# A change to a kernel

A Trainium2 kernel in Tile. Each change is traced through the code before it is run; then its result is given, and at the end why.

## The inputs

From the reference program:

~~~python
D_MODEL = 2048
BATCH = 1
SEQ = 512
DEPTH = 1
DEC_BATCH = 8
DEC_SEQ = 1
PAST_LEN = 256
PAGE_SIZE = 128
M_HEADS = 4
M_DK = 128
M_DV = 256
F_HEADS = 8
F_DH = 128
D_FF = 5632
CONV_W = 3
CHUNK = 128
Q_BLOCK = 128
NORM_EPS = 1e-6
M_QK = M_HEADS * M_DK
M_V = M_HEADS * M_DV
F_W = F_HEADS * F_DH
SPLIT_SIZES = (M_QK, M_QK, M_V, M_V, M_HEADS, M_HEADS, F_W, F_W, F_W, F_HEADS, D_MODEL, D_MODEL)
SPLIT_POINTS = tuple(sum(SPLIT_SIZES[:i + 1]) for i in range(len(SPLIT_SIZES) - 1))
P_IN = sum(SPLIT_SIZES)
IDX_M_FORGET = 5
IDX_F_FORGET = 9
kernel_name = 'hybrid_mlstm_fox_convffn_adaln_step'
~~~

The reference program's inputs, by name, type and shape:

~~~text
x_prompt: float32 [1, 512, 2048]
x_sample: float32 [8, 1, 2048]
c_prompt: float32 [1, 2048]
c_sample: float32 [8, 2048]
cache_k: float32 [1, 20, 128, 8, 128]
cache_v: float32 [1, 20, 128, 8, 128]
cache_logf: float32 [1, 20, 128, 8]
page_table: int32 [8, 2]
state_C: float32 [1, 8, 4, 256, 128]
state_n: float32 [1, 8, 4, 128]
state_m: float32 [1, 8, 4]
state_conv: float32 [1, 8, 2, 5632]
w_ada: float32 [1, 2048, 12288]
b_ada: float32 [1, 12288]
norm1_w: float32 [1, 2048]
w_in: float32 [1, 2048, 10256]
b_in: float32 [1, 10256]
m_hnorm_w: float32 [1, 1024]
f_qnorm_w: float32 [1, 128]
f_knorm_w: float32 [1, 128]
w_proj_a: float32 [1, 1024, 2048]
w_proj_b: float32 [1, 1024, 2048]
w_out: float32 [1, 2048, 2048]
norm2_w: float32 [1, 2048]
w_ffn_in: float32 [1, 2048, 11264]
conv_w: float32 [1, 3, 5632]
conv_b: float32 [1, 5632]
w_ffn_out: float32 [1, 5632, 2048]
~~~

## The kernel

This version passes the check below. Parts that the changes do not touch are left out, as marked.

~~~python
from contextlib import ExitStack
import numpy as np
import concourse.bass as bass
import concourse.tile as tile
from concourse import mybir
from concourse._compat import with_exitstack
from concourse.masks import make_identity
F32 = mybir.dt.float32
F32R = mybir.dt.float32r
BF16 = mybir.dt.bfloat16
I32 = mybir.dt.int32
AF = mybir.ActivationFunctionType
ALU = mybir.AluOpType
AX = mybir.AxisListType
P = 128
DM = 2048
KC = DM // P
SEQ = 512
NS = 8
N = SEQ + NS
HN = N // 2
# ... lines 22 to 34 left out
C_ADA = 0
# ... lines 36 to 51 left out
def tile_hybrid_step(ctx: ExitStack, tc: tile.TileContext, I, O):
    nc = tc.nc
    S, V, G, T = nc.scalar, nc.vector, nc.gpsimd, nc.tensor
    cp = ctx.enter_context(tc.tile_pool(name="cp", bufs=1))
    cm = tc.alloc_tile_pool(name="cm", bufs=1, side="right")
    wp = ctx.enter_context(tc.tile_pool(name="wp", bufs=2))
    hp = ctx.enter_context(tc.tile_pool(name="hp", bufs=2 * KC))
    sp = ctx.enter_context(tc.tile_pool(name="sp", bufs=33))
    tp = ctx.enter_context(tc.tile_pool(name="tp", bufs=4))
    pa = ctx.enter_context(tc.tile_pool(name="pa", bufs=2, space=bass.MemoryType.PSUM))
    pm = ctx.enter_context(tc.tile_pool(name="pm", bufs=4, space=bass.MemoryType.PSUM))
# ... lines 63 to 73 left out
    def pt(name, dt=F32):
        return sp.tile([P, 528], dt, tag="p", name=nm(name), bufs=8)
    def tiny(name):
        return tp.tile([P, 32], F32, tag="tiny", name=nm(name), bufs=12)
    def mm_ps(name):
        return pm.tile([P, 512], F32, tag="mm", name=nm(name))
    def acc_ps(name):
        return pa.tile([P, 2, 512], F32, tag="acc", name=nm(name))
    def dram(shape, name):
        return dp.tile(shape, F32, tag=nm(name), name=nm(name))
    def log_exp():
# ... lines 85 to 89 left out
    cs = const([P, KC, 32], "cs")
# ... lines 91 to 106 left out
    G.affine_select(mask_m, mask_m, pattern=[[1, P]], compare_op=ALU.is_ge, fill=NEG,
                    base=0, channel_multiplier=-1)
    mask_f = mconst([P, P], "mask_f", BF16)
    G.memset(mask_f, 0.0)
    G.affine_select(mask_f, mask_f, pattern=[[-1, P]], compare_op=ALU.is_ge, fill=NEG,
                    base=0, channel_multiplier=1)
# ... lines 113 to 125 left out
        return wp.tile([P, 1024], F32, tag="raw", name=nm("raw"), bufs=8)
    def wraw(src):
        raw = raw_tile()
        with tc.high_priority():
            nc.sync.dma_start(raw[:, :src.shape[1]], src)
        return raw
# ... lines 132 to 135 left out
        wh, wl = ((more[0] if more and turn[0] % 3 == 0 else wp).tile([P, 1024], F32R, tag=t, name=nm(t))
                  for t in ("wh", "wl"))
# ... lines 138 to 143 left out
    def wsplit(src, raw=None):
        with tc.high_priority():
            return wtwo([raw or wraw(src)], src.shape[1])
    def on(f, *a):
        return lambda: f(*a)
# ... lines 149 to 162 left out
    def dense(src, xs, name, raw=None):
        acc = acc_ps(name)
# ... lines 165 to 183 left out
            hi = hp.tile([P, 528], F32R, tag="hl", name=nm(name + "h"))
            lo = hp.tile([P, 528], F32R, tag="hl", name=nm(name + "l"))
# ... lines 186 to 196 left out
    class Pair:
# ... lines 198 to 218 left out
        def split(self, n):
            src = {1: (0, 0), 2: (0, 1), 4: (1, 1), 5: 1, 6: 2, 3: 4, 7: 3}[n]
            whole = None if isinstance(src, int) or self.early == 1 else self.s[src]
# ... lines 222 to 261 left out
    def run_pairs(units, early, late, start=None):
        loads = {2: {1: ((0, 0),), 2: ((1, 0), (1, 1)), 5: ((0, 1),)},
                 1: {1: ((0, 0),), 3: ((1, 0), (1, 1)), 5: ((0, 1),)}}[early]
        for t in range(-early if start is None else start, 7 * len(units) + 5):
            u, r = divmod(t, 7)
            now, nxt = (units[v] if 0 <= v < len(units) else None for v in (u, u + 1))
            if 0 <= u - 1 < len(units):
                units[u - 1].after(r + 7)
            if now:
                if r > 0:
                    now.take(now.order[r - 1])
                now.ahead(r)
            if nxt:
                if r in loads and now:
                    nxt.load(*loads[r])
                if r >= 7 - early:
                    nxt.ahead(r - 7)
            if t in late:
                late[t]()
            if now:
                now.product(now.order[r])
# ... lines 283 to 286 left out
        for ps, a, b in parts:
# ... lines 288 to 310 left out
        ps = [mm_ps("ms") for _ in range(2)]
# ... lines 312 to 322 left out
        ps = mm_ps(name)
        T.matmul(ps, sel[:, i:i + 1].to_broadcast([P, P]), rows[:, :SEQ], start=True, stop=True)
        return ps
    ada = const([P, 96, 9], "ada")
    def ada_mm(ps, steps, pinned):
        for g, (k, w, first, last) in enumerate(steps):
            ins = T.matmul(ps[32 * g:32 * g + 32, :], cs[:, k, :], w, start=first, stop=last, tile_position=(0, 32 * g))
            if pinned and g == 0:
                tc.keep_in_program_order(ins)
    def ada_out(ps, n):
        sb = cm.tile([P, 512], F32, tag="ads", name=nm("ads"))
        tc.keep_in_program_order(S.copy(sb[:, :n * P], ps[:, :n * P]))
        return sb
    def ada_turn(sb, n):
        p2 = mm_ps("adq")
        for j in range(n):
            T.transpose(p2[:, j * P:(j + 1) * P], sb[:, j * P:(j + 1) * P], ident)
        return p2[:, :n * P].rearrange("p (j g i) -> p j g i", j=n, g=4)
    def wide(c, n):
        return sv[:, c:c + n].unsqueeze(2).to_broadcast([P, n, 9])
    def ada_add_one(c0, n, ncol):
        dst = ada[:, c0:c0 + n, :]
        V.tensor_scalar(dst, dst, 1.0, None, op0=ALU.add)
        V.tensor_tensor(dst, dst, wide(ncol, n), op=ALU.mult)
    class First:
# ... lines 348 to 352 left out
        def load(self, end=KC):
            while self.todo:
# ... lines 355 to 363 left out
                for which in (SC1, SH1):
                    raw = (hp, sp)[tag == "s"].tile([P, 528], F32, tag=tag, name=nm("ar"))
# ... lines 366 to 370 left out
        def part(self, c0, n, s):
            w = n * P
            if s == 0:
                self.ps = mm_ps("adp")
# ... lines 375 to 382 left out
        def finish(self, c0, n):
            t = ada_turn(ada_out(self.ps, n), n)
            for i, which in enumerate((SC1, SH1)):
                d0 = which * 16 + c0
                dst = ada[:, d0:d0 + n, :]
# ... lines 388 to 395 left out
    def ada_steps(which):
        box = []
        col0 = which * DM
        def part(k):
            if k == 0:
                box.append(mm_ps("adp"))
            raw = [[wraw(I["w_ada"][i * P:(i + 1) * P, col0 + e * 1024:col0 + (e + 1) * 1024]) for e in range(2)]
# ... lines 403 to 408 left out
        def last():
            t = ada_turn(box[1], 4)
            c0 = which * 16
            dst = ada[:, c0:c0 + 16, :].rearrange("p (g j) i -> p j g i", g=4)
            bias = wide(C_ADA + c0, 16).rearrange("p (g j) i -> p j g i", g=4)
# ... lines 414 to 418 left out
    SH1, SC1, G1, SH2, SC2, G2 = range(6)
# ... lines 420 to 425 left out
    def scaled(dst, src, c, sc, halves=(0, 1)):
        a = sc * 16 + c
        c0, c1 = halves[0] * HN, min(SEQ, halves[-1] * HN + HN)
# ... lines 429 to 437 left out
    def load_group():
        if groups:
            c0, j0, m = groups.pop(0)
            raw = raw_tile()
# ... lines 442 to 444 left out
    for _ in range(4):
# ... lines 446 to 466 left out
    for i, (c0, n) in enumerate(phases):
# ... lines 468 to 471 left out
        for j in range(NPRE):
# ... lines 473 to 479 left out
            acc = acc_ps("pre")
# ... lines 481 to 486 left out
            acc = acc[:, :, :HN]
# ... lines 488 to 508 left out
    tc.keep_in_program_order(G.iota(io, pattern=[[0, 1]], base=0, channel_multiplier=1))
# ... lines 510 to 513 left out
    V.tensor_scalar(ptf, ptf, float(P), iof, op0=ALU.mult, op1=ALU.add)
# ... lines 515 to 519 left out
        V.tensor_scalar(t, ptf, 2.0, float(e), op0=ALU.mult, op1=ALU.add)
# ... lines 521 to 524 left out
        return G.indirect_dma_start(dst, None, src, bass.IndirectOffsetOnAxis(ap=idx, axis=0))
# ... lines 526 to 529 left out
    acc, gt, _ = w_in("gates")
    S.activation(z2(gt), acc, AF.Identity, bias=col(C_BG))
# ... lines 532 to 562 left out
        ps = mm_ps("ltp")
# ... lines 564 to 580 left out
        mm, m = cm[cur][:MH, :SEQ], cm[1 - cur][:MH, :SEQ]
# ... lines 582 to 585 left out
        S.activation(m, m, AF.Exp, scale=-1.0)
# ... lines 587 to 591 left out
        ps = mm_ps("aTp")
# ... lines 593 to 597 left out
        V.tensor_tensor(msr, igs, lfm, op=ALU.subtract)
        V.tensor_tensor(msr, msr, m0, op=ALU.max)
        V.tensor_tensor(msr, msr, lfm, op=ALU.add)
# ... lines 601 to 607 left out
        ps = mm_ps("scb")
# ... lines 609 to 617 left out
    def m_proj(kind):
        acc, t, n = w_in("m" + kind)
# ... lines 620 to 648 left out
        ps = mm_ps("ST")
# ... lines 650 to 661 left out
        ps = mm_ps("qkt")
# ... lines 663 to 687 left out
    def m_values(H, jj):
        ps = mm_ps("vtp")
# ... lines 690 to 696 left out
        S.copy(v3[:, :, :256], ps.rearrange("p (j c) -> p j c", j=2))
# ... lines 698 to 701 left out
        else:
            H.vr.append(halves_r(ps[:, :256], 256, 2))
    def m_states(H):
# ... lines 705 to 710 left out
        for bg_ in range(2):
            b0 = bg_ * 4
            qk_b = []
            for w in range(2):
                t = pt("qkb")
                nc.sync.dma_start(t[:, :512].rearrange("p (b d) -> p b d", b=4),
                                  dq[hh, b0:b0 + 4, w].partition_broadcast(P))
                qk_b.append(t[:, :512].rearrange("p (b d) -> p b d", b=4))
            for e in range(2):
                c0 = pt("c0")
                c3 = c0[:, :512].rearrange("p (b d) -> p b d", b=4)
                nc.sync.dma_start(c3, I["state_C"][hh, e, :, b0:b0 + 4, :])
                tmp = pt("tmp")
# ... lines 724 to 731 left out
    def m_den(H):
        psd = mm_ps("den")
        for j in range(NB - 1):
            for i, d in enumerate(H.dts[j]):
# ... lines 736 to 742 left out
        V.tensor_tensor(rd, rd, pse, op=ALU.max)
        V.reciprocal(rd, rd)
    def m_num(H, e):
        psn = mm_ps("num")
# ... lines 747 to 752 left out
        H.hm.append(t)
        if e == 1:
            H.dts = H.rd = H.vr = None
    def m_keys(H):
        ps = mm_ps("ktp")
# ... lines 758 to 762 left out
    def m_state(H):
        ps = mm_ps("Cp")
# ... lines 765 to 767 left out
        S.copy(cpo[:, :257], ps[:, :257])
        G.dma_start(O["Cp"][H.i], cpo[:, :257])
        H.kt = H.vt = None
    def m_tokens(H):
# ... lines 772 to 779 left out
        sq = [pt("sq") for _ in range(2)]
# ... lines 781 to 784 left out
    def m_out(H):
        r = rsqrt(sums_r(H.sq), 1.0 / 256)
        for e in range(2):
# ... lines 788 to 791 left out
            ya.append(split(sp, "s", t, "ya"))
        if H.i == MH - 1:
            G.dma_start(O["ns"], nso)
    def three(ps, w, x, first, last):
        for i, (a, b) in enumerate(((w[0], x[0]), (w[0], x[1]), (w[1], x[0]))):
            T.matmul(ps, a, b, start=(first and i == 0), stop=(last and i == 2))
    for hh in range(MH):
# ... lines 799 to 802 left out
        bg += [None, on(m_decay, H), on(m_rows, H), None, None, None]
        bg += [on(m_scores, H, j) for j in range(NB)] + [on(m_dots, H)]
        H.v = [m_proj("v"), m_proj("v")]
        bg += [None, on(m_values, H, 0), on(m_values, H, 1), on(m_states, H), None, on(m_den, H), None, on(m_bound, H),
               on(m_keys, H), None, None, None, on(m_num, H, 0), None, on(m_num, H, 1), None, on(m_state, H)]
        H.o = [m_proj("o"), m_proj("o")]
        bg += [None] * 12 + [on(m_tokens, H)] + [None] * 6 + [on(m_out, H)]
    dmg = dram([KC, P, N], "dmg")
    def w_gate(j, which):
        i = 1 + 24 + 24 + which * KC + j
        acc = dense(I["w_in"][i], h, "gate")
        sg = st("sgm")
        S.activation(z2(sg), acc, AF.Sigmoid, bias=col(C_BIN + i - 1))
# ... lines 816 to 819 left out
    while bg:
        sgs.append(w_gate(len(sgs), 0))
# ... lines 822 to 827 left out
    def h_sums(i):
        u = [pt("hu") for _ in range(2)]
        for t, c in zip(u, (i, 8 + i)):
            V.tensor_tensor(t[:, :N], h[c][0][:, :N].bitcast(F32), h[c][1][:, :N].bitcast(F32), op=ALU.add)
        b11, b12, b21, b22 = (t[:, o:o + HN] for t in u for o in (0, HN))
        V.tensor_tensor(b11, b11, b12, op=ALU.subtract)
        V.tensor_tensor(b12, b22, b12, op=ALU.subtract)
        V.scalar_tensor_tensor(b22, b22, -1.0, b11, op0=ALU.mult, op1=ALU.subtract)
        V.scalar_tensor_tensor(b21, b22, -1.0, b21, op0=ALU.mult, op1=ALU.subtract)
        for n, f in ((5, b11), (6, b22), (7, b12), (4, b21)):
            t = st("hf", F32R) if n in (5, 6) else pt("hf", F32R)
            hX[n][i] = hi, lo = parts_of(t)
            S.copy(hi, f)
# ... lines 841 to 846 left out
    class GatePair(Pair):
        def __init__(self, gates, order):
            self.gates = gates
            super().__init__([I["w_in"][49 + g] for g in gates], hX, order, 1)
        def temp(self, name):
            return pt(name)
# ... lines 853 to 858 left out
        def out(self, e):
            g = self.gates[e]
            parts = (self.tt[:, :HN], self.tg[:, :HN]) if e == 0 else (self.tg[:, HN:N], self.tt[:, HN:N])
            for z, t in enumerate(parts):
# ... lines 863 to 865 left out
                G.dma_start((dmg[g] if g < KC else dsg[g - KC])[:, o], t)
        def after(self, r):
# ... lines 868 to 870 left out
            if r == 7:
                S.activation(self.tg[:, HN:N], self.x, AF.Sigmoid, bias=b[1], scale=-1.0)
                self.pa = []
                for g in self.gates:
                    self.pa.append(pt("pao") if g < KC else None)
                    if g < KC:
                        nc.sync.dma_start(self.pa[-1][:, :N], dmg[g])
            if r == 8:
                S.activation(self.tt[:, HN:N], self.tt[:, HN:N], AF.Sigmoid, bias=b[1], scale=-1.0)
                S.activation(self.tt[:, :HN], self.tt[:, :HN], AF.Sigmoid, bias=b[0])
                S.activation(self.tg[:, :HN], self.tg[:, :HN], AF.Sigmoid, bias=b[0])
# ... lines 882 to 887 left out
    class ValuePair(GatePair):
        def __init__(self, heads):
            self.heads = heads
            self.chunks = [25 + 3 * hh + 2 for hh in heads]
            Pair.__init__(self, [I["w_in"][i] for i in self.chunks], hX, ORDER, 1)
        def out(self, e):
            hh = self.heads[e]
            parts = (self.tt[:, :HN], self.tg[:, :HN]) if e == 0 else (self.tg[:, HN:N], self.tt[:, HN:N])
            for z, t in enumerate(parts):
# ... lines 897 to 899 left out
        def after(self, r):
# ... lines 901 to 903 left out
            if r == 7:
                S.activation(self.tg[:, HN:N], self.x, AF.Identity, bias=b[1], scale=-1.0)
            if r == 8:
                S.activation(self.tt[:, HN:N], self.tt[:, HN:N], AF.Identity, bias=b[1], scale=-1.0)
                S.activation(self.tt[:, :HN], self.tt[:, :HN], AF.Identity, bias=b[0])
                S.activation(self.tg[:, :HN], self.tg[:, :HN], AF.Identity, bias=b[0])
# ... lines 910 to 915 left out
    units = [GatePair(gates[2 * i:2 * i + 2], ORDER if i else ORDER1) for i in range(len(gates) // 2)]
    units[2:2] = [ValuePair((2 * i, 2 * i + 1)) for i in range(FH // 2)]
    early = {}
    for j in range(KC):
        if j == KC - 3:
            early = {c: wraw(I["w_pa"][c]) for c in range(j, KC)}
        if j == KC - 2:
            units[0].load((0, 0), (1, 0))
        if j == KC - 1:
            units[0].load((1, 1), (0, 1))
        acc = dense(I["w_pa"][j], ya, "pa", raw=early.pop(j, None))
        if j == KC - 1:
            with tc.high_priority():
                units[0].split(1)
                units[0].total(1)
                units[0].total(2)
        if j < NG:
            t = sgs[j]
            V.tensor_tensor(z2(t), acc, z2(t), op=ALU.mult)
        else:
            t = pt("pao")
            S.copy(z2(t), acc)
        G.dma_start(dmg[j], t[:, :N])
# ... lines 939 to 944 left out
    T, V, S = (Ordered(tc, e) for e in (T, V, S))
# ... lines 946 to 950 left out
    run_pairs(units, 1, {}, 0)
    hX = units = t = None
    T, V, S = nc.tensor, nc.vector, nc.scalar
# ... lines 954 to 961 left out
    psb = mm_ps("sbias")
# ... lines 963 to 980 left out
    def f_norm(t, nw, out):
        parts = sums_r(out.sq)
        r, u = st("rr"), pt("rt")
        for ps, a, b in parts:
            S.activation(r[:, a:b], ps, AF.Ln, scale=1.0 / DK, bias=eps)
        S.activation(r[:, :N], r[:, :N], AF.Exp, scale=-0.5)
        S.activation(u[:, :N], r[:, :N], AF.Square, scale=(0.5 / DK) ** 0.5)
        for ps, a, b in parts:
# ... lines 989 to 996 left out
    def f_norm_q(H):
        if H.i == 0:
            log_exp()
# ... lines 1000 to 1002 left out
    def f_square(H, t):
        sq = pt("sq")
        S.activation(sq[:, :N], t[:, :N], AF.Square)
        H.sq = parts_r(sq, V)
    def f_values(H):
        ps = mm_ps("vtp")
# ... lines 1009 to 1012 left out
        S.copy(H.last[:, :P], ps[:, 3 * P:])
    def f_forget(H):
        psb = spread(R["nF"], H.i, "nFb")
        H.nf = st("nfb")
        S.copy(H.nf[:, :SEQ], psb)
    def f_scores(H, i):
        n = (i + 1) * P
        ps = mm_ps("fS")
# ... lines 1021 to 1029 left out
        S.activation(s[:, :n], s[:, :n], AF.Exp, bias=sm[:, 0:1], accum_out=sm[:, 1:2])
        V.reciprocal(sm[:, 1:2], sm[:, 1:2])
        V.tensor_scalar(s[:, :n], s[:, :n], sm[:, 1:2], None, op0=ALU.mult)
        H.p.append(s)
        if i == NB - 1:
            H.q = H.k = H.v = H.qr = H.kr = H.nf = None
    def f_turn(H, j):
        w = SEQ - j * P
        ps = mm_ps("fPT")
# ... lines 1039 to 1041 left out
        H.pt[j] = split(sp, "s", ps, "fp", w)
        if j == 1:
            S.copy(H.last[:, P:2 * P], ps[:, w:w + P])
    def f_attend(H, j):
        if j == 0:
            H.y = mm_ps("fy")
        o = slice(j * P, (j + 1) * P)
        if j < NB - 1:
            three(H.y[:, j * P:], [t[:, o] for t in H.vt], [t[:, :SEQ - j * P] for t in H.pt.pop(j)], j == 0, False)
# ... lines 1051 to 1053 left out
        yf.append(st("yf"))
        S.copy(yf[-1][:, :SEQ], H.y)
        H.vt = H.last = H.y = None
    def f_proj(H, i):
        wi[0] = 25 + 3 * H.i + i
        acc, t, n = w_in("fi")
        S.activation(z2(t), acc, AF.Identity, bias=col(C_BIN + n - 1))
# ... lines 1061 to 1067 left out
    def s_rows(e):
        ps = mm_ps("qSt")
        T.transpose(ps[:32, :P], qS[:, e].rearrange("p b h -> p (b h)"), ident)
        qrow = pt("qrow")
        V.tensor_copy(qrow[:32, :P], ps[:32, :P])
        nc.sync.dma_start(dqf[e].rearrange("b (h d) -> (b h) d", h=4), qrow[:32, :P])
    def s_load(i):
        e, b = divmod(i, NS)
        qb = pt("qb")
        nc.sync.dma_start(qb[:, :512], dqf[e, b].partition_broadcast(P))
        kps = [pt("kp") for _ in range(NPG)]
        W.k[i] = qb, kps
        for g, kp in enumerate(kps):
            gather(kp[:, :512], I["cache_k"], idx_h[e][:, b * NPG + g:b * NPG + g + 1])
    def s_scores(i):
        e, b = divmod(i, NS)
        qb, kps = W.k.pop(i)
        v = Ordered(tc, nc.vector)
        for g, kp in enumerate(kps):
# ... lines 1087 to 1090 left out
        V.tensor_tensor(sc, sc, sbias, op=ALU.add)
    def s_softmax():
        pqk = pt("pqk")[:, :64]
        V.tensor_tensor(pqk.rearrange("p (b e h) -> p e b h", b=NS, e=2), qS, kS, op=ALU.mult)
        ps = mm_ps("sS")
# ... lines 1096 to 1101 left out
        S.activation(pp[:64, :257], ps[:64, :257], AF.Exp, bias=sm[:64, 0:1], accum_out=sm[:64, 1:2])
        V.reciprocal(sm[:64, 1:2], sm[:64, 1:2])
        V.tensor_scalar(pp[:64, :257], pp[:64, :257], sm[:64, 1:2], None, op0=ALU.mult)
    def s_weights():
        ps = mm_ps("sPT")
# ... lines 1107 to 1116 left out
    def s_gather(i):
        e, g, b = i // 8 % 2, i // 4 % 2, i // 16 * 4 + i % 4
        W.v[i] = (pt if i // 4 % 2 else st)("vp")
        gather(W.v[i][:, :512], I["cache_v"], idx_h[e][:, b * NPG + g:b * NPG + g + 1])
    def s_attend(n):
        g = n % 2
        if g == 0:
            W.o = mm_ps("sO")
        for b4 in range(4):
            T.matmul(W.o[32 * b4:32 * b4 + 32, :], W.pz[:, g, n // 4 * 4 + b4, :], W.v.pop(n * 4 + b4)[:, :512],
                     start=(g == 0), stop=(g == NPG - 1), tile_position=(0, 32 * b4))
        if g == 1:
            W.ob = pt("ob")
            S.copy(W.ob[:, :512], W.o)
    def s_heads(i):
        bg4, e = divmod(i, 2)
        ob = W.ob
        ps = mm_ps("sOT")
# ... lines 1135 to 1142 left out
    def at(chunk, k, f, *a):
        plan.setdefault(chunk * KC + k, []).append(on(f, *a))
    heads = []
    for hh in range(FH):
        H = Head()
        H.i, H.p, H.pt = hh, [], {}
        heads.append(H)
# ... lines 1150 to 1162 left out
    for e, c in enumerate((7, 15)):
# ... lines 1164 to 1192 left out
    bg += [on(run, plan[i]) if i in plan else None for i in range(max(plan) + 1)]
# ... lines 1194 to 1201 left out
    mg = [None] * KC
    calls[:] = 0, 0, 1
    def fetch_gate(j):
        mg[j] = st("sgm")
        nc.sync.dma_start(mg[j][:, :N], dsg[j])
    for j in range(NB2, KC):
        if j == NB2 + 3:
            calls[:] = 0, 1, 5
        mg[j] = w_gate(j, 1)
# ... lines 1211 to 1214 left out
    for hh in range(FH):
        hi, lo = yf[hh]
        S.copy(hi[:, SEQ:N], yS[:, :, hh])
        V.tensor_tensor(lo[:, SEQ:N], yS[:, :, hh], hi[:, SEQ:N].bitcast(F32), op=ALU.subtract)
    h = None
    mX = {n: [None] * 8 for n in range(1, 8)}
    def hl_parts(pool, tag, src, n=N):
        hi, lo = (pool.tile([P, 528], F32R, tag=tag, name=nm("mf")) for _ in range(2))
        S.copy(hi[:, :n], src[:, :n])
        V.tensor_tensor(lo[:, :n], src[:, :n], hi[:, :n].bitcast(F32), op=ALU.subtract)
        return [(hi[:, o:o + HN], lo[:, o:o + HN]) for o in (0, HN)]
    def m_first(i):
        a = mg[i]
# ... lines 1228 to 1236 stand in the diff
        V.scalar_tensor_tensor(b22, b22, -1.0, b11, op0=ALU.mult, op1=ALU.subtract)
        V.scalar_tensor_tensor(b21, b22, -1.0, b21, op0=ALU.mult, op1=ALU.subtract)
        mX[5][i], mX[7][i] = hl_parts(hp, "hl", a)
        for n, f in ((6, b22), (4, b21)):
            t = (st if i == 7 else pt)("mf", F32R)
            hi, lo = mX[n][i] = parts_of(t)
            S.copy(hi, f)
            V.tensor_tensor(lo, f, hi.bitcast(F32), op=ALU.subtract)
            if i < 7:
                G.dma_start(dxf[i + 8 * (n == 4)][:, :N], t[:, :N])
        mg[i] = mg[8 + i] = None
    dx2, dxa = dram([KC, P, N], "dx2"), dram([KC, P, N], "dxa")
    neg = {}
    class AddPair(Pair):
        def fetch(self, src):
            self.x2 = []
            for e in range(2):
                self.x2.append(self.x2_tile())
                nc.sync.dma_start(self.x2[e][:, :N], src(self.c + e))
        def add(self, e, z, t):
            x2, a = self.x2[e], self.which * 16 + self.c + e
            c0, c1 = z * HN, min(SEQ, z * HN + HN)
            V.scalar_tensor_tensor(x2[:, c0:c1], t[:, :c1 - c0],
                                   neg[self.which][:, self.c + e:self.c + e + 1] if e else ada[:, a, 0:1],
                                   x2[:, c0:c1], op0=ALU.mult, op1=ALU.add)
            if z:
                g = tiny("gs")
                V.tensor_tensor(g[:, :NS], t[:, SEQ - HN:HN], ada[:, a, 1:9], op=ALU.mult)
# ... lines 1265 to 1277 left out
    def negative(which):
        neg[which] = tiny("ng")
        V.tensor_scalar(neg[which][:, :KC], ada[:, which * 16:which * 16 + KC, 0], -1.0, None, op0=ALU.mult)
    def scale2(u, t, c):
        a = SC2 * 16 + c
        S.activation(u[:, :SEQ], t[:, :SEQ], AF.Identity, scale=ada[:, a, 0:1])
        V.tensor_tensor(u[:, SEQ:N], t[:, SEQ:N], ada[:, a, 1:9], op=ALU.mult)
    tot = []
    class WoPair(AddPair):
        which = G1
        def __init__(self, c):
            super().__init__([I["w_out"][c + e] for e in range(2)], mX, ORDER if c else ORDER1, 2)
# ... lines 1290 to 1292 left out
        def ahead(self, r):
            super().ahead(r)
            if r == 0:
                self.fetch(lambda c: I["xT"][:, c, :])
        def done(self, e):
# ... lines 1298 to 1301 left out
            if tot:
                sq = pt("sq")
                S.activation(sq[:, :N], x2[:, :N], AF.Square)
                G.dma_start(tot[0][:, :N], sq[:, :N], accum_op=ALU.add)
            else:
                tot.append(st("tot"))
                S.activation(tot[0][:, :N], x2[:, :N], AF.Square)
            u = pt("u")
# ... lines 1310 to 1316 left out
                return
            if r == 7:
                self.add(1, 0, self.x)
                self.done(0)
            if r == 8:
                self.done(1)
                self.__dict__.clear()
        def end(self, step):
            if step == 0:
# ... lines 1326 to 1331 stand in the diff
    order = [j for i in range(8) for j in (i, 8 + i)]
    early = {}
    for n, j in enumerate(order):
        if n == KC - 3:
            early = {c: wraw(I["w_pb"][c]) for c in order[n:]}
        if n == KC - 2:
            assert not pending
            flush()
            b0 = SH2 * 16
            V.tensor_tensor(ada[:, b0:b0 + 16, 1:9], ada[:, b0:b0 + 16, 1:9],
                            ada[:, b0:b0 + 16, 0:1].to_broadcast([P, 16, NS]), op=ALU.subtract)
            dsh = tiny("dsh")
            V.tensor_tensor(dsh[:, :8], ada[:, b0 + 8:b0 + 16, 0], ada[:, b0:b0 + 8, 0], op=ALU.subtract)
            negative(G1)
            cm.release()
            cf = tc.alloc_tile_pool(name="cf", bufs=1, side="right")
            units[0].load((0, 0), (0, 1))
        if n == KC - 1:
# ... lines 1350 to 1357 stand in the diff
            turn[0] = 0
            with tc.high_priority():
                units[0].split(1)
                units[0].total(1)
                units[0].total(2)
# ... lines 1363 to 1373 stand in the diff
    def products(out, parts, k0, n, xs, zs, last):
        wh, wl = parts
        for k in range(k0, k0 + n):
            xh, xl = xs[k]
            o = slice((k - k0) * P, (k - k0 + 1) * P)
            for i, (a, b) in enumerate(((wh, xh), (wh, xl), (wl, xh))):
                for z in zs:
                    T.matmul(out[z], a[:, o], b[:, z * HN:(z + 1) * HN], start=(k == 0 and i == 0),
                             stop=(k == last and i == 2))
    raws = {}
    def load2(u, o, e):
        raws[u, o, e] = wraw(I["w_fi"][u + o * KF][:, e * 1024:(e + 1) * 1024])
    def parts2(u, o, e):
        return wtwo([raws.pop((u, o, e))], 1024)
    T, V, S = (Ordered(tc, e) for e in (T, V, S))
    xa, ws = [None] * KC, []
    W2 = units[-1]
    for n in (6, 4):
        for i in range(7):
            t = st("mf", F32R)
            G.dma_start(t[:, :N], dxf[i + 8 * (n == 4)][:, :N])
            mX[n][i] = parts_of(t)
    def fetch_xa(cs):
        for c in cs:
            xa[c] = st("xa")
            nc.sync.dma_start(xa[c][:, :N], dxa[c])
    def half_squares(z):
        a, b = z * HN, (z + 1) * HN
        if z:
            W2.sq = [pt("sq") for _ in range(2)]
        for e in range(2):
            S.activation(W2.sq[e][:, a:b], W2.x2[e][:, a:b], AF.Square)
    def half_norm(z):
        a, b = z * HN, (z + 1) * HN
        ps = mm_ps("ms")[:, :HN]
        for i, (w, t) in enumerate(((onesr, W2.tot[0]), (onesr, W2.tot[1]), (ones, W2.sq[0]), (ones, W2.sq[1]))):
            T.matmul(ps, w, t[:, a:b], start=(i == 0), stop=(i == 3))
        rsqrt([(ps, a, b)], 1.0 / DM, r2)
    def tot_parts():
        W2.tot = parts_r(tot.pop(), V)
    def first_weights(o):
        ws.append(parts2(0, o, 0))
# ... lines 1416 to 1422 stand in the diff
    def form():
        n = n_form[0]
        n_form[0] += 1
        in_hp = n % 2 or n < 8 if n < 32 else n < 32 + 20
        return hp.tile([P, 528], F32R, tag="hl", name=nm("bf")) if in_hp else st("bf", F32R)
    stc = cf.tile([P, KF, 2, NS], F32, tag="stc", name="stc")
    nc.sync.dma_start(stc, I["state_conv"])
    cvp = cf.tile([P, KF, 2], F32, tag="cvp", name="cvp")
    dff = dram([KF, P, N], "dff")
    def conv_start(f, at):
        c = st("cc")
        S.activation(c[:, :N], at[:, 2:2 + N], AF.Identity, scale=col(C_CW + 2 * KF + f), bias=col(C_CB + f))
# ... lines 1435 to 1445 left out
    def new_at():
        at = st("at")
        G.memset(at[:, 0:2], 0.0)
        return at
    X = {n: [None] * 8 for n in range(1, 8)}
    hb = {}
    def features(e, z, between={}):
        c0, c2 = z * HN, (z + 1) * HN
        first = (e, z) == (0, 1)
        for j in range(8 + 2):
            i = e * 8 + j
            if j < 8:
                u = xa[i]
                V.tensor_tensor(u[:, c0:c2], u[:, c0:c2], r2[:, c0:c2], op=ALU.mult)
                if z:
                    (V if i == 0 else G).tensor_tensor(u[:, SEQ:N], u[:, SEQ:N], ada[:, b0 + i, 1:9], op=ALU.add)
                hb[i, z] = form()
                S.activation(parts_of(hb[i, z])[0], u[:, c0:c2], AF.Identity, bias=shift(i))
# ... lines 1464 to 1468 left out
    acc = [[[t[:, z, :HN] for z in range(2)] for t in (acc_ps("fa"), acc_ps("fg"))]]
    def beside(some, e, z, ks=range(8)):
        for k in ks:
            for u, o, w in some:
                n = len([1 for x in done if x == (u, o, z)])
                done.append((u, o, z))
                three_of(acc[u][o][z], w, k * P, parts_of(hb[e * 8 + k, z]), n == 0, n == KC - 1)
    def eight(u, o, e, zs, w):
        for z in zs:
# ... lines 1478 to 1488 stand in the diff
        c = part.pop(f)
        S.activation(c[:, :N], c[:, :N], AF.Gelu_apprx_tanh)
        for z in range(2):
            o = slice(z * HN, (z + 1) * HN)
            V.tensor_tensor(c[:, o], acc[f][1][z], c[:, o], op=ALU.mult)
        acc[f] = None
        G.dma_start(dff[f], c[:, :N])
    def sums_of(i):
        a, b = xa[i], xa[8 + i]
        b11, b12, b21, b22 = a[:, :HN], a[:, HN:N], b[:, :HN], b[:, HN:N]
        V.tensor_tensor(b11, b11, b12, op=ALU.subtract)
# ... lines 1500 to 1502 left out
    def sum_parts(n):
        src = [{5: xa[i][:, :HN], 7: xa[i][:, HN:N], 4: xa[8 + i][:, :HN], 6: xa[8 + i][:, HN:N]}[n] for i in range(8)]
        for j in range(8 + 1):
            if j < 8:
                X[n][j] = parts_of(form())
                hi = X[n][j][0]
                if n == 6:
                    S.mul(hi, src[j], -1.0)
                else:
                    S.copy(hi, src[j])
            if j >= 1:
                hi, lo = X[n][j - 1]
                if n == 6:
# ... lines 1516 to 1537 stand in the diff
        xa[KC - 2 + e] = st("xa")
        scale2(xa[KC - 2 + e], W2.x2[e], KC - 2 + e)
# ... lines 1540 to 1550 stand in the diff
    r2 = None
    sums_of(0)
# ... lines 1553 to 1568 stand in the diff
    load2(2, 1, 1)
    for i in range(4, 6):
        sums_of(i)
    whole_conv(1)
    eight(1, 1, 1, (0, 1), w)
    w0 = parts2(2, 0, 1)
# ... lines 1575 to 1580 stand in the diff
    sum_parts(6)
    w0 = None
    class FfnPair(Pair):
        def __init__(self, f, order):
            super().__init__((I["w_fi"][f], I["w_fi"][KF + f]), X, order, 2)
            self.f = f
        def c11(self):
            V.tensor_tensor(self.at[:, 2:2 + HN], self.z, self.tt[:, :HN], op=ALU.add)
        def c12(self):
            self.at = new_at()
# ... lines 1591 to 1605 left out
    class Whole:
        def __init__(self, f0):
            self.f0, self.fs, self.raw, self.w, self.acc = f0, [], {}, {}, {}
        def features(self, i):
            t = pt("fr")
            nc.sync.dma_start(t[:, :N], dff[self.f0 + i])
            self.raw["f", i] = t
        def split_features(self, i):
            t = self.raw.pop(("f", i))
            hi, lo = (hp.tile([P, 528], F32R, tag="hl", name=nm("fe")) if i < 2 else st("fe", F32R) for _ in range(2))
            S.copy(hi[:, :N], t[:, :N])
            V.tensor_tensor(lo[:, :N], t[:, :N], hi[:, :N].bitcast(F32), op=ALU.subtract)
            self.fs.append((hi, lo))
        def load(self, c):
            if c < KC:
                self.raw[c] = wraw(I["w_fo"][c][:, self.f0 * P:(self.f0 + NR) * P])
        def split(self, c):
            if c < KC:
                self.w[c] = wtwo([self.raw.pop(c)], NR * P)
        def products(self, c):
            out = self.acc[c] = [mm_ps("fo")[:, :HN] for _ in range(2)]
            products(out, self.w.pop(c), 0, NR, self.fs, (0, 1), NR - 1)
            if c == KC - 1:
                self.fs = None
        def out(self, c):
            t = pt("fo")
            acc = self.acc.pop(c)
            for z in range(2):
                S.activation(t[:, z * HN:(z + 1) * HN], acc[z], AF.Identity, scale=ada[:, G2 * 16 + c, 0:1])
            V.tensor_tensor(t[:, SEQ:N], acc[1][:, SEQ - HN:], ada[:, G2 * 16 + c, 1:9], op=ALU.mult)
            G.dma_start(dx2[c], t[:, :N], accum_op=ALU.add)
        def turn(self, c):
# ... lines 1638 to 1641 left out
            for _ in range(2 if c % 3 == 1 else 1):
                if self.forms:
                    self.forms.pop(0)()
            self.products(c)
        def begin(self, t):
            def a():
                for c in range(3):
                    self.load(c)
                for i in range(2):
                    self.features(i)
            def b(i):
                def f():
                    self.split_features(i)
                    self.split_features(i + 1)
                    for j in (i + 2, i + 3):
                        if j < NR:
                            self.features(j)
                    if i + 2 == NR:
                        self.forms.pop(0)()
                        self.split(0)
                        self.split(1)
                return f
            return {t - 5: a, t - 3: b(0), t - 2: b(2), t - 1: b(4), **{t + c: on(self.turn, c) for c in range(5)}}
    def forms_of(f0):
        fX = {n: [None] * 8 for n in range(1, 8)}
        raw, b4 = {}, []
        def load(i):
            if i < 8:
                raw[i] = [pt("fr") for _ in range(2)]
                for t, f in zip(raw[i], (f0 + i, f0 + 8 + i)):
                    nc.sync.dma_start(t[:, :N], dff[f])
        def hl(n, i):
            return st("ff", F32R) if n == 5 or n == 6 and i % 2 else hp.tile([P, 528], F32R, tag="hl", name=nm("ff"))
        def low(hi, lo, src):
            V.tensor_tensor(lo, src, hi.bitcast(F32), op=ALU.subtract)
        def one(i):
            if i < 8:
                a, b = raw[i]
                fX[1][i] = parts_of(hl(1, i))
                S.copy(fX[1][i][0], a[:, :HN])
                hi, lo = hl(2, i), hl(2, i)
                S.copy(hi[:, :N], b[:, :N])
                fX[2][i], fX[3][i] = ((hi[:, o:o + HN], lo[:, o:o + HN]) for o in (0, HN))
                raw[i] += [hi, lo]
            if i > 0:
                a, b, hi, lo = raw.pop(i - 1)
# ... lines 1688 to 1690 left out
        def two(i):
            a, b, hi, lo = raw[i]
# ... lines 1693 to 1698 left out
            if i % 2 == 0:
                b4.append(st("b4"))
            V.scalar_tensor_tensor(b4[-1][:, i % 2 * HN:i % 2 * HN + HN], b22, -1.0, b21, op0=ALU.mult, op1=ALU.subtract)
            hi, lo = hl(5, i), hl(5, i)
            S.copy(hi[:, :N], a[:, :N])
            fX[5][i], fX[7][i] = ((hi[:, o:o + HN], lo[:, o:o + HN]) for o in (0, HN))
            fX[6][i] = parts_of(hl(6, i))
            S.copy(fX[6][i][0], b22)
            raw[i][2:] = [hi, lo]
        def last(j):
# ... lines 1709 to 1711 left out
            S.copy(hi[:, :N], t[:, :N])
# ... lines 1713 to 1715 left out
        steps = [on(load, 0)]
        for i in range(8):
            steps += [on(one, i), on(two, i)]
        return fX, steps + [on(one, 8)], [on(last, j) for j in range(4)]
    class FoPair(AddPair):
        which = G2
        def __init__(self, c, f0, fX):
            super().__init__([I["w_fo"][c + e][:, f0 * P:(f0 + 16) * P] for e in range(2)], fX, ORDER, 2)
            self.c, self.end = c, f0 + 16 == KF
        def x2_tile(self):
            return hp.tile([P, 528], F32, tag="hl", name=nm("x2"))
# ... lines 1727 to 1741 left out
    def units_of(whole, f0):
        fX, whole.forms, last = forms_of(f0)
        return [FoPair(c, f0, fX) for c in range(0, KC, 2)], last
    def rest_of(whole, units, last):
        for c in range(5, KC - 2):
            whole.turn(c)
            if c == KC - 4:
                units[0].load((0, 0), (1, 0), (1, 1))
        units[0].load((0, 1))
# ... lines 1751 to 1787 stand in the diff
    units, last = pairs1
    run_pairs(units, 2, {**rest_of(whole[0], units, last), **whole[1].begin(7 * len(units))})
    units, last = pairs2
    run_pairs(units, 2, rest_of(whole[1], units, last))
    cf.release()
_OUTS = {
    "yT": [P, KC, N], "kT": [P, FH, N], "vT": [P, FH, N], "lf": [FH, N],
    "Cp": [MH, P, 257], "mp": [MH, 1], "Cs": [MH, 2, P, NS, P], "ns": [P, MH, NS], "ms": [MH, NS],
    "cvp": [P, KF, 2], "cvs": [P, KF, 2, NS],
}
def _pack(inp):
# ... lines 1799 to 1808 left out
    d["w_ada"] = a["w_ada"][0]
    wi, bi = a["w_in"][0], a["b_in"][0]
    gate = np.zeros((DM, P), f)
    bg = np.zeros((P,), f)
    for dst, src, n in ((0, 3072, 4), (32, 3076, 4), (64, 6152, 8)):
        gate[:, dst:dst + n] = wi[:, src:src + n]
        bg[dst:dst + n] = bi[src:src + n]
    order = []
    for h in range(MH):
        order += [h * 128, 512 + h * 128, 1024 + h * 256, 1152 + h * 256, 2048 + h * 256, 2176 + h * 256]
    for h in range(FH):
        order += [3080 + h * 128, 4104 + h * 128, 5128 + h * 128]
    order += [6160 + j * 128 for j in range(32)]
    cols = np.concatenate([np.arange(o, o + P) for o in order])
# ... lines 1823 to 1843 left out
def _unpack(o):
    y = o["yT"].transpose(2, 1, 0).reshape(N, DM)
# ... lines 1846 to 1861 left out
def kernel(**inputs):
# ... lines 1863 to 1866 left out
    I = {k: nc.dram_tensor("in_" + k, v.shape, mybir.dt.from_np(v.dtype), kind="ExternalInput").ap()
         for k, v in arrays.items()}
    O = {k: nc.dram_tensor("out_" + k, s, F32, kind="ExternalOutput").ap() for k, s in _OUTS.items()}
    with tile.TileContext(nc) as tc:
        tile_hybrid_step(tc, I, O)
    r = _run(nc, [{"in_" + k: v for k, v in arrays.items()}], core_ids=[0])
    return _unpack({k: r.results[0]["out_" + k] for k in _OUTS})
~~~

## The check

Each version is built for the chip and then run in the instruction-level simulator with its race detector on. The run must end, and the outputs must be finite and agree with the reference within bounds. A version can fail by a data race, a semaphore race, a deadlock, NaN or inf, wrong values, a read of memory that it has not written, or a refusal by the build. The simulator fills memory that was never written with NaN and refuses most reads of bytes that still belong to an earlier tile. Tile gives a tile its slot at its first write; tiles of one tag take their slots in the order in which the code first writes them, while other ready work may be reordered; a deadlock over slots is found when the kernel is built.

## Change 1, to the kernel above

~~~diff
--- before.py
+++ after.py
@@ -1228,9 +1228,12 @@
         hi, lo = mX[1][i] = parts_of(st("mf", F32R))
         S.copy(hi, a[:, :HN])
         V.tensor_tensor(lo, a[:, :HN], hi.bitcast(F32), op=ALU.subtract)
-    def m_forms(i):
+    def m_second(i):
+        mX[2][i], mX[3][i] = hl_parts(hp, "hl", mg[8 + i])
+    def m_forms(i, second=True):
         a, b = mg[i], mg[8 + i]
-        mX[2][i], mX[3][i] = hl_parts(hp, "hl", b)
+        if second:
+            m_second(i)
         b11, b12, b21, b22 = (t[:, o:o + HN] for t in (a, b) for o in (0, HN))
         V.tensor_tensor(b11, b11, b12, op=ALU.subtract)
         V.tensor_tensor(b12, b22, b12, op=ALU.subtract)
@@ -1326,6 +1329,7 @@
                 self.add(1, 0, self.x)
             if step == 1:
                 super().c11()
+                self.x = self.y = self.z = None
                 self.done(0)
                 self.done(1)
     units = [WoPair(c) for c in range(0, KC, 2)]
@@ -1350,8 +1354,9 @@
             units[0].load((1, 0), (1, 1))
         if n % 2 == 0 and n // 2 + 2 < NB2:
             fetch_gate(n // 2 + 2)
-        old = pt("mgo")
-        nc.sync.dma_start(old[:, :N], dmg[j])
+        if n >= KC - 2:
+            old = pt("mgo")
+            nc.sync.dma_start(old[:, :N], dmg[j])
         acc = dense(I["w_pb"][j], yf, "pb", raw=early.pop(j, None))
         if n == KC - 1:
             more.append(cf)
@@ -1363,11 +1368,17 @@
                 turn[0] = 2
                 units[0].split(2)
         V.tensor_tensor(z2(mg[j]), acc, z2(mg[j]), op=ALU.mult)
-        V.tensor_tensor(mg[j][:, :N], mg[j][:, :N], old[:, :N], op=ALU.add)
-        if j < 8:
-            m_first(j)
+        if n < KC - 2:
+            G.dma_start(mg[j][:, :N], dmg[j], accum_op=ALU.add)
         else:
-            m_forms(j - 8)
+            V.tensor_tensor(mg[j][:, :N], mg[j][:, :N], old[:, :N], op=ALU.add)
+        for i in order[n - 1:n] + order[n:] * (n == KC - 1):
+            if i < 8:
+                m_first(i)
+            elif i < KC - 1:
+                m_forms(i - 8)
+            else:
+                m_second(7)
     yf = old = None
     def shift(c):
         return ada[:, b0 + c, 0:1]
@@ -1416,7 +1427,7 @@
         load2(1, o, 0)
     r2 = st("rr")
     run_pairs(units, 2, {
-        9: log_exp, 50: lambda: fetch_xa(range(8)), 51: lambda: (load2(0, 0, 0), load2(0, 1, 0)), 53: tot_parts,
+        0: lambda: m_forms(7, False), 9: log_exp, 50: lambda: fetch_xa(range(8)), 51: lambda: (load2(0, 0, 0), load2(0, 1, 0)), 53: tot_parts,
         54: lambda: (first_weights(0), half_squares(1)), 55: lambda: (first_weights(1), half_norm(1))}, 0)
     mX = units = None
     n_form = [0]
@@ -1478,11 +1489,15 @@
             beside([(u, o, w)], e, z)
     done = []
     part = {}
-    def whole_conv(f):
-        at = new_at()
+    def whole_copy(f):
+        part[f] = at = new_at()
         for z in range(2):
             S.copy(at[:, 2 + z * HN:2 + (z + 1) * HN], acc[f][0][z])
         acc[f][0] = None
+    def whole_conv(f):
+        if f not in part:
+            whole_copy(f)
+        at = part[f]
         part[f] = conv_start(f, at)
         conv_end(f, at, part[f])
     def whole_gate(f):
@@ -1516,22 +1531,53 @@
                     V.scalar_tensor_tensor(lo, src[j - 1], -1.0, hi.bitcast(F32), op0=ALU.mult, op1=ALU.subtract)
                 else:
                     V.tensor_tensor(lo, src[j - 1], hi.bitcast(F32), op=ALU.subtract)
+    box = {}
+    def g2_load(k):
+        box["raw"] = [[wraw(I["w_ada"][i * P:(i + 1) * P, G2 * DM + e * 1024:G2 * DM + (e + 1) * 1024])
+                       for e in range(2)] for i in (k, k + 1)]
+    def g2_room():
+        (_, a), (b, c) = fbt[1], fbt[0]
+        return [(c, 0, 252), (b, 252, 504), (a, 504, 512)]
+    def g2_product(k):
+        for i, t in zip((k, k + 1), box.pop("raw")):
+            for g in range(4):
+                for bank, a, b in g2_room():
+                    T.matmul(bank[32 * g:32 * g + 32, HN:HN + b - a], cs[:, i, :],
+                             t[g // 2][:, g % 2 * 512 + a:g % 2 * 512 + b], start=False, stop=(i == KC - 1),
+                             tile_position=(0, 32 * g), skip_group_check=True)
+        if k < KC - 2:
+            g2_load(k + 2)
+    def g2_out():
+        box["sb"] = pt("ads")
+        for bank, a, b in g2_room():
+            S.copy(box["sb"][:, a:b], bank[:, HN:HN + b - a])
+    def g2_turn():
+        t = ada_turn(box.pop("sb"), 4)
+        c0 = G2 * 16
+        dst = ada[:, c0:c0 + 16, :].rearrange("p (g j) i -> p j g i", g=4)
+        bias = wide(C_ADA + c0, 16).rearrange("p (g j) i -> p j g i", g=4)
+        for j in range(4):
+            V.tensor_tensor(dst[:, j], t[:, j, :, :9], bias[:, j], op=ALU.add)
+        negative(G2)
     features(0, 1, {0: lambda: W2.end(0), 2: lambda: W2.end(1), 3: lambda: half_squares(0), 6: lambda: ws.append(parts2(1, 0, 0))})
     load2(0, 0, 1)
     some = [(0, 0, ws[0]), (0, 1, ws[1])]
     beside(some, 0, 1, range(4))
     half_norm(0)
-    acc.append([[mm_ps("fb")[:, :HN] for z in range(2)] for o in range(2)])
+    fbt = [[mm_ps("fb") for z in range(2)] for o in range(2)]
+    acc.append([[t[:, :HN] for t in ts] for ts in fbt])
     beside(some, 0, 1, range(4, 8))
     fetch_xa(range(8, KC - 2))
     eight(1, 0, 0, (1,), ws[2])
     features(0, 0)
     beside(some, 0, 0)
+    g2_load(0)
     eight(1, 0, 0, (0,), ws[2])
     ws = some = None
     w = parts2(1, 1, 0)
     load2(0, 1, 1)
     eight(1, 1, 0, (1, 0), w)
+    g2_product(0)
     some = [(0, 0, parts2(0, 0, 1))]
     load2(1, 0, 1)
     for e in range(2):
@@ -1540,11 +1586,14 @@
     W2.__dict__.clear()
     features(1, 1, {3: lambda: some.append((0, 1, parts2(0, 1, 1)))})
     load2(2, 0, 0)
+    g2_product(2)
     beside(some, 1, 1)
     w = parts2(1, 0, 1)
     load2(2, 1, 0)
     features(1, 0)
+    g2_product(4)
     beside(some, 1, 0)
+    g2_product(6)
     some = None
     for i in range(8):
         X[1][i], X[2][i], X[3][i] = (parts_of(hb[q]) for q in ((i, 0), (8 + i, 0), (8 + i, 1)))
@@ -1553,16 +1602,22 @@
     whole_conv(0)
     w0 = parts2(2, 0, 0)
     load2(1, 1, 1)
+    g2_product(8)
     eight(1, 0, 1, (0, 1), w)
     whole_gate(0)
     sums_of(1)
     acc.append([[t[:, z, :HN] for z in range(2)] for t in (acc_ps("fa"), acc_ps("fg"))])
+    g2_product(10)
     eight(2, 0, 0, (1, 0), w0)
     w0 = parts2(2, 1, 0)
     load2(2, 0, 1)
     for i in range(2, 4):
         sums_of(i)
+    g2_product(12)
     eight(2, 1, 0, (1, 0), w0)
+    g2_product(14)
+    g2_out()
+    fbt = None
     for i in range(8):
         hb.pop((i, 1))
     w = parts2(1, 1, 1)
@@ -1575,6 +1630,7 @@
     for i in range(6, 8):
         sums_of(i)
     eight(2, 0, 1, (0, 1), w0)
+    g2_turn()
     w = parts2(2, 1, 1)
     sum_parts(5)
     whole_gate(1)
@@ -1751,37 +1807,14 @@
         late = {-2: on(whole.turn, KC - 2), -1: on(whole.turn, KC - 1)}
         late.update({r: on(lambda r: (r == 0 and whole.out(KC - 1), last[r]()), r) for r in range(4)})
         return late
-    box = {}
-    def g2_load(k):
-        box["raw"] = [pt("ar") for _ in range(4)]
-        for g, t in enumerate(box["raw"]):
-            nc.sync.dma_start(t[:, :512], I["w_ada"][k * P:(k + 1) * P, G2 * DM + g * 512:G2 * DM + (g + 1) * 512])
-    def g2_product(k):
-        if k == 0:
-            box["ps"] = mm_ps("adp")
-        ada_mm(box["ps"], [(k, t[:, :512], k == 0, k == KC - 1) for t in box.pop("raw")], False)
-    def g2_out():
-        box["sb"] = pt("ads")
-        S.copy(box["sb"][:, :512], box.pop("ps"))
-    def g2_turn():
-        t = ada_turn(box.pop("sb"), 4)
-        c0 = G2 * 16
-        dst = ada[:, c0:c0 + 16, :].rearrange("p (g j) i -> p j g i", g=4)
-        bias = wide(C_ADA + c0, 16).rearrange("p (g j) i -> p j g i", g=4)
-        for j in range(4):
-            V.tensor_tensor(dst[:, j], t[:, j, :, :9], bias[:, j], op=ALU.add)
-        negative(G2)
-    g2 = {}
-    for k in range(KC):
-        g2.update({7 * (4 + 2 * k) + 2: on(g2_load, k), 7 * (4 + 2 * k) + 5: on(g2_product, k)})
-    g2.update({7 * 36: g2_out, 7 * 36 + 2: g2_turn})
     units = [FfnPair(f, ORDER1 if f == 3 else ORDER) for f in range(3, KF)]
     units[0].load((0, 0), (1, 0), (1, 1), (0, 1))
     whole = [Whole(0), Whole(KF // 2)]
     pairs1, pairs2 = units_of(whole[0], NR), units_of(whole[1], KF // 2 + NR)
-    run_pairs(units, 2, {-2: lambda: eight(2, 1, 1, (0, 1), w), -1: lambda: (whole_conv(2), sum_parts(7)),
-                         0: lambda: whole_gate(2), 3: lambda: sum_parts(4),
-                         **g2, **whole[0].begin(7 * len(units))})
+    run_pairs(units, 2, {-2: lambda: eight(2, 1, 1, (0, 1), w), -1: lambda: whole_copy(2),
+                         1: lambda: whole_conv(2), 2: lambda: sum_parts(7), 3: lambda: whole_gate(2),
+                         4: lambda: sum_parts(4),
+                         **whole[0].begin(7 * len(units))})
     G.dma_start(O["cvp"], cvp)
     G.dma_start(O["cvs"], stc)
     X = xa = hb = acc = units = w = None
~~~

### Trace

1. Hunks in order.
- `m_second`/`m_forms(i, second=True)`: splits off the `mX[2]`, `mX[3]` forms (hp tag "hl").
- `WoPair.end`: drops `x`, `y`, `z` at step 1.
- `w_pb` loop: `old` only for n >= 14; otherwise `G.dma_start(mg[j][:, :N], dmg[j], accum_op=ALU.add)`; forms one trip later.
- `run_pairs`: late entry 0 runs `m_forms(7, False)`.
- `whole_copy` split from `whole_conv`, passed through `part`.
- New `g2_*`: accumulate into columns HN.. of three "fb" banks; weights in "raw" (8 slots); output in `pt("ads")`.
- `fbt` holds the four whole "fb" tiles; calls placed among `eight` and `features`.
- Old G2 code removed; late steps of the FFN pairs moved.

2. The deferred forms. `order` is 0, 8, 1, 9, ..., 7, 15. At n=0 the slice `order[-1:0]` is empty. At n=1 it is [0], so `m_first(0)`. At n=2 it is [8], so `m_forms(0)`; mg[0] and mg[8] were finished at n=0 and n=1. At n=9 it is [4] (`order[8]`), so `m_first(4)`. At n=14, `order[13:14]` is [14], giving `m_forms(6)`. At n=15 it is [7] + [15]: `m_first(7)` and `m_second(7)`. All sixteen are covered once, and mg[7], mg[15] stay until late entry 0.

3. Does anything read `mX[4..7][7]` too early? `run_pairs(..., 0)` starts at t=0, where `late[t]()` stands before `now.product(now.order[r])`. Every product therefore follows `m_forms(7, False)` in code order. `mX[1]`, `mX[2]`, `mX[3]` for 7 come from n=15. In `m_forms`, `mg[7]` is changed in place after `m_first` and `m_second` read it, and Tile orders those. hp holds 16 tiles for `mX[2/3]` and 16 for `mX[5/7]`, which is 32 = 2 * KC as before. Tag "s" gains only mg[7] and mg[15] for a while: 8 (`mX[1]`) + 14 reloads + 2 + r2 + 2 new forms is 27, under 33 even with `tot` and two x2 tiles.

4. The accumulating DMA. It is issued on G, where the Trainium skill's DMA page puts accumulate. Destination is SBUF F32, source DRAM F32, no cast. That page warns that nothing holds the bytes between its read and write. Here `V.tensor_tensor(z2(mg[j]), acc, ...)` writes before it and `S.copy` or V reads after it, all on the same tile; `dmg[j]` is a tracked DRAM tile written by an earlier DMA. No second writer of mg[j] is in flight. Closed by the tracked accesses. For n = 14, 15 `old` is allocated and read under matching conditions.

5. Clearing `x`, `y`, `z` in `end`: `add(1, 0, self.x)` is step 0 and `super().c11()` is called before the clearing. Later uses are `W2.x2`, `W2.sq`, `W2.tot`. Lines of `done` are partly left out; its printed part names only x2, tot and u.

6. G2 geometry. N = 520, so HN = 260 and a bank of 512 fp32 leaves 252 columns. `g2_room` gives 252 + 252 + 8 = 512. Bytes: (260 + 252) * 4 = 2048, exactly the bank. For g=3, a=252: rhs is `t[1][:, 512+252:512+504]`, weight columns 1536+252 on, the right slice. The third piece, 504:512, goes to columns 260:268. `g2_out` copies the same columns to `a:b`, filling 512.

7. Is `start=False` on the first G2 matmul safe? The PSUM page says a first_mm clears the bits of the whole bank on the quadrants written, and a later matmul without it overwrites where clear. The banks are c = fbt[0][1], b = fbt[0][0], a = fbt[1][1]. Their groups start at `eight(1, 0, 0, (1,), ws[2])`, `eight(1, 0, 0, (0,), ws[2])` and `eight(1, 1, 0, (1, 0), w)`, each by `n == 0` in `beside`. M = 128 there, so all four quadrants are cleared. `g2_product(0)` stands after all three, and T is `Ordered`. Its i=0 matmul overwrites columns 260 on, i=1..15 accumulate.

8. Could a later start wipe the G2 sums? `done` counts entries per (u, o, z), so for e=1 n is 8..15 and start is False. G2 matmuls touch 32 columns of the array at row tile 0, and the main matmuls also use row 0, so the row-tile collision does not arise. Main columns 0:260 and G2 columns 260: are disjoint, so bits set per quadrant and column do not mix. `skip_group_check` avoids the group check for the interleaving. Closed.

9. Readers of those banks. `g2_out` comes after `g2_product(14)`; S reads, then `eight(1, 1, 1, (0, 1), w)` writes bank a again. Same bank, two engines: Tile serializes by bank within a tensor. `whole_conv(1)` reads fbt[0] later.

10. PSUM slots: pm has 4 and "fb" takes all. `g2_turn` needs `mm_ps("adq")`. It follows `whole_conv(1)`, the last access of fbt[0][0] and fbt[0][1], and `fbt = None` precedes it. Two slots are free. No other mm_ps is printed between.

11. Raw slots, 8. At `g2_load(0)` (1,1,0) and (0,0,1) are held: 2 + 4 = 6. After `parts2(1, 1, 0)` and `load2(0, 1, 1)`: 6. `g2_product(0)` consumes 4 and loads 4; even if loop variable `t` holds two, 2 + 2 + 4 = 8. Middle: before `g2_product(8)`, (2,1,0), (1,1,1) and 4; again at most 8. Last load at `g2_product(12)`: (1,1,1), (2,0,1) + 4 = 6. `g2_product(14)` loads none. No raw tile waits on a later consumer, so no cycle.

12. `pt("ads")` is one of 8 "p" slots, from `g2_out` to `g2_turn`; the printed code between uses xa and form, not pt. `negative(G2)` takes one tiny of 12, and it now lives earlier. `ada` G2 is read only by `Whole.out` and `FoPair`, all later. The `cs`, `sv` and `ident` tiles were already read later than this by the removed code, and cs is a `const`.

13. `part`: `whole_copy(2)` at -1 stores at; `whole_conv(2)` at 1 finds it, replaces it with c; `whole_gate(2)` at 3 pops c. For f = 0, 1 the copy is made inside. acc[2][0] is freed at -1 and acc[2][1] at 3; one pa pair of banks stays free, and `now.take` precedes each next product, so products can proceed even if they use pa. Their pool is in omitted lines.

14. Does `sum_parts(7)` at t=2 and `sum_parts(4)` at t=4 come before the products? Late runs before the product of the same t. This needs ORDER1 to place 7 at position 2 or later and 4 at position 4 or later; ORDER1 is left out. The preparation order 5, 6, 7, 4 fits a list where 4 comes late.

15. Tag "s" there: 12 forms (hb) + 16 xa + at = 29; c makes 30 at t=1; at goes; `sum_parts(7)` frees eight xa while adding four. Room of three remains under 33 for pair temporaries, whose pool is unprinted. This is the narrow spot, yet no printed line overfills it.

16. Weighing: the riskiest new access is the unstarted G2 accumulation in shared banks, closed by the placement of `g2_product(0)` after `eight(1, 1, 0, (1, 0), w)`. Remaining doubts are ORDER1 and the "s" slots near t=1, where a failure would be a build refusal or a deadlock. The forecast is a pass.

Verdict before the run: it passes the check (chance of passing: 77 in 100).

### Result

The version passed the check. It also gave the right result on a Trainium2 chip.

## Why change 1 passed

A near version deadlocked:

~~~text
DeadlockException: Deadlock detected!
Tile fb2751_18602 (needed by I-18830, InstMatmult from kernel.py::50) is waiting for a slot of tag 'mm' of pool 'pm' (bufs=4); all of that tag's slots are held by adp2741_18546, fb2749_18600, fb2750_18601, fb2752_18603.
Tile wh2798_18976 (needed by I-18978, InstTensorCopy from kernel.py::50) is waiting for a slot of tag 'wh' of pool 'wp' (bufs=2); all of that tag's slots are held by wh2771_18784, wh2778_18854.
[cut]
~~~

From that version to this one (the hunks that bear on the fault; 3 others are left out):

~~~diff
--- before.py
+++ after.py
@@ -1425,30 +1426,7 @@
         ws.append(parts2(0, o, 0))
         load2(1, o, 0)
-    box = {}
-    def g2_load(k):
-        box["raw"] = [[wraw(I["w_ada"][i * P:(i + 1) * P, G2 * DM + e * 1024:G2 * DM + (e + 1) * 1024])
-                       for e in range(2)] for i in (k, k + 1)]
-    def g2_product(k):
-        if k == 0:
-            box["ps"] = mm_ps("adp")
-        for i, t in zip((k, k + 1), box.pop("raw")):
-            ada_mm(box["ps"], [(i, t[g // 2][:, g % 2 * 512:(g % 2 + 1) * 512], i == 0, i == KC - 1) for g in range(4)],
-                   False)
-        if k < KC - 2:
-            g2_load(k + 2)
-    def g2_out():
-        box["sb"] = pt("ads")
-        S.copy(box["sb"][:, :512], box.pop("ps"))
-    def g2_turn():
-        t = ada_turn(box.pop("sb"), 4)
-        c0 = G2 * 16
-        dst = ada[:, c0:c0 + 16, :].rearrange("p (g j) i -> p j g i", g=4)
-        bias = wide(C_ADA + c0, 16).rearrange("p (g j) i -> p j g i", g=4)
-        for j in range(4):
-            V.tensor_tensor(dst[:, j], t[:, j, :, :9], bias[:, j], op=ALU.add)
-        negative(G2)
     r2 = st("rr")
     run_pairs(units, 2, {
-        0: lambda: m_forms(7, False), 9: log_exp, 52: lambda: g2_load(0), 50: lambda: fetch_xa(range(8)), 51: lambda: (load2(0, 0, 0), load2(0, 1, 0)), 53: tot_parts,
+        0: lambda: m_forms(7, False), 9: log_exp, 50: lambda: fetch_xa(range(8)), 51: lambda: (load2(0, 0, 0), load2(0, 1, 0)), 53: tot_parts,
         54: lambda: (first_weights(0), half_squares(1)), 55: lambda: (first_weights(1), half_norm(1))}, 0)
     mX = units = None
@@ -1554,23 +1532,51 @@
                 else:
                     V.tensor_tensor(lo, src[j - 1], hi.bitcast(F32), op=ALU.subtract)
+    box = {}
+    def g2_load(k):
+        box["raw"] = [[wraw(I["w_ada"][i * P:(i + 1) * P, G2 * DM + e * 1024:G2 * DM + (e + 1) * 1024])
+                       for e in range(2)] for i in (k, k + 1)]
+    def g2_room():
+        (_, a), (b, c) = fbt[1], fbt[0]
+        return [(c, 0, 252), (b, 252, 504), (a, 504, 512)]
+    def g2_product(k):
+        for i, t in zip((k, k + 1), box.pop("raw")):
+            for g in range(4):
+                for bank, a, b in g2_room():
+                    T.matmul(bank[32 * g:32 * g + 32, HN:HN + b - a], cs[:, i, :],
+                             t[g // 2][:, g % 2 * 512 + a:g % 2 * 512 + b], start=False, stop=(i == KC - 1),
+                             tile_position=(0, 32 * g), skip_group_check=True)
+        if k < KC - 2:
+            g2_load(k + 2)
+    def g2_out():
+        box["sb"] = pt("ads")
+        for bank, a, b in g2_room():
+            S.copy(box["sb"][:, a:b], bank[:, HN:HN + b - a])
+    def g2_turn():
+        t = ada_turn(box.pop("sb"), 4)
+        c0 = G2 * 16
+        dst = ada[:, c0:c0 + 16, :].rearrange("p (g j) i -> p j g i", g=4)
+        bias = wide(C_ADA + c0, 16).rearrange("p (g j) i -> p j g i", g=4)
+        for j in range(4):
+            V.tensor_tensor(dst[:, j], t[:, j, :, :9], bias[:, j], op=ALU.add)
+        negative(G2)
     features(0, 1, {0: lambda: W2.end(0), 2: lambda: W2.end(1), 3: lambda: half_squares(0), 6: lambda: ws.append(parts2(1, 0, 0))})
     load2(0, 0, 1)
     some = [(0, 0, ws[0]), (0, 1, ws[1])]
-    g2_product(0)
     beside(some, 0, 1, range(4))
     half_norm(0)
-    acc.append([[mm_ps("fb")[:, :HN] for z in range(2)] for o in range(2)])
+    fbt = [[mm_ps("fb") for z in range(2)] for o in range(2)]
+    acc.append([[t[:, :HN] for t in ts] for ts in fbt])
     beside(some, 0, 1, range(4, 8))
     fetch_xa(range(8, KC - 2))
     eight(1, 0, 0, (1,), ws[2])
     features(0, 0)
-    g2_product(2)
     beside(some, 0, 0)
+    g2_load(0)
     eight(1, 0, 0, (0,), ws[2])
     ws = some = None
     w = parts2(1, 1, 0)
     load2(0, 1, 1)
-    g2_product(4)
     eight(1, 1, 0, (1, 0), w)
+    g2_product(0)
     some = [(0, 0, parts2(0, 0, 1))]
     load2(1, 0, 1)
@@ -1608,4 +1616,7 @@
     g2_product(12)
     eight(2, 1, 0, (1, 0), w0)
+    g2_product(14)
+    g2_out()
+    fbt = None
     for i in range(8):
         hb.pop((i, 1))
@@ -1615,12 +1626,10 @@
         sums_of(i)
     whole_conv(1)
-    g2_product(14)
     eight(1, 1, 1, (0, 1), w)
-    g2_out()
     w0 = parts2(2, 0, 1)
     for i in range(6, 8):
         sums_of(i)
+    eight(2, 0, 1, (0, 1), w0)
     g2_turn()
-    eight(2, 0, 1, (0, 1), w0)
     w = parts2(2, 1, 1)
     sum_parts(5)
~~~

The easiest place to break was PSUM. `pm` has `bufs=4`, and `fbt = [[mm_ps("fb") for z in range(2)] for o in range(2)]` takes all four "mm" slots, so the G2 sums have no slot of their own.

In the near version `box["ps"] = mm_ps("adp")` was first written before the fb tiles and freed only by `g2_out`, after `eight(1, 1, 1, (0, 1), w)`. The message shows the result: `adp2741`, `fb2749`, `fb2750` and `fb2752` hold the slots and `fb2751` waits. By creation order `fb2751` is o=1, z=0, so I-18830 is likely a matmul of `eight(1, 1, 0, (1, 0), w)`, which writes z=1 first. The release of adp needs matmuls later in the ordered stream. The `wh` wait is likely a consequence.

Here `g2_room` places 252 + 252 + 8 columns in the free part of three fb banks (512 - 260 = 252), so no fifth slot is asked for. `start=False` is sound because `g2_product(0)` follows the first matmul of all three banks. The Trainium skill's PSUM page says that a first_mm clears the whole bank's bits on the quadrants written and that a later matmul without it overwrites where they are clear. `g2_turn` takes its "adq" slot only after `whole_conv(1)`. The slot limit comes from the code and the message.

The trace in hindsight. The forecast was right. Steps 7 and 10 decided it: the overwrite on cleared bits, and four fb tiles filling the "mm" tag.

Step 12 is false twice. "uses xa and form": between `g2_out` and `g2_turn` nothing printed calls `form`; `whole_conv(1)` takes "s" tiles through `new_at` and `st("cc")`. "read only by `Whole.out` and `FoPair`": `negative(G2)` in `g2_turn` also reads those `ada` columns, after they are written.

Two smaller slips change nothing. Step 3 says that `m_second` reads `mg[7]`, but `m_second(7)` reads `mg[15]`, which `m_forms` also changes in place later. Step 5 says that the printed part of `done` names only x2, tot and u, but it also names `sq`.

Steps 5, 13, 14 and 15 rested partly on left-out lines. The pass settles the order that `ORDER1` needs and the "s" slots near t=1; the recounts 29 and 30 hold, pair temporaries apart.

To carry over. When a long accumulation is added beside tiles that fill a PSUM tag, count the slots from its first write to its evacuation. If it shares their banks instead, check that every bank's start matmul precedes its first unstarted one and covers the quadrants it writes, that no later start falls in that bank before the sums are complete, and that columns are disjoint.
